# A change to a kernel

A Trainium2 kernel in Tile for eight cores. Each change is traced through the code before it is run; then its result is given, and at the end why.

## The inputs

From the reference program:

~~~python
D_MODEL = 1024
BATCH = 1
SEQ = 256
DEPTH = 2
GROUP_HEADS = 4
HEAD_DIM = 64
GROUP_WIDTH = GROUP_HEADS * HEAD_DIM
N_GROUPS = 4
D_MIX = N_GROUPS * GROUP_WIDTH
BLOCK = 128
RET_CHUNK = 128
MLA_Q_RANK = 256
MLA_KV_RANK = 128
MLA_NOPE = 64
MLA_ROPE = 32
MLA_V = 64
ROPE_BASE = 10000.0
FORGET_BIAS_INIT = 4.0
PEER_HEADS = 8
PEER_KEYS = 128
PEER_EXPERTS = PEER_KEYS * PEER_KEYS
PEER_HALF = 128
PEER_QDIM = 2 * PEER_HALF
PEER_TOPK = 16
PEER_CHUNK = 128
EPS = 1e-6
IN_SPLITS = (GROUP_WIDTH,) * 4 + (GROUP_WIDTH,) * 3 + (GROUP_HEADS,) + (GROUP_WIDTH,) * 3 + (MLA_Q_RANK, MLA_KV_RANK, MLA_ROPE)
D_IN = sum(IN_SPLITS)
kernel_name = 'hybrid_ret_fox_sb_mla_peer'
_drawn_inputs = setup_float32
def setup_float32(seed: int = 0) -> dict:
    key = jax.random.key(0)
    ks = jax.random.split(key, 16)
    f32 = jnp.float32
    def normal(k, shape, scale):
        return jax.random.normal(k, shape, f32) * scale
    def gain(k, shape):
        return 1.0 + 0.02 * jax.random.normal(k, shape, f32)
    return {
        'x': normal(ks[0], (BATCH, SEQ, D_MODEL), 1.0),
        'norm_mix': gain(ks[1], (DEPTH, D_MODEL)),
        'w_in': normal(ks[2], (DEPTH, D_MODEL, D_IN), D_MODEL ** -0.5),
        'b_forget': FORGET_BIAS_INIT + 0.5 * jax.random.normal(ks[3], (DEPTH, GROUP_HEADS), f32),
        'norm_cq': gain(ks[4], (DEPTH, MLA_Q_RANK)),
        'norm_ckv': gain(ks[5], (DEPTH, MLA_KV_RANK)),
        'w_uq': normal(ks[6], (DEPTH, MLA_Q_RANK, GROUP_HEADS * (MLA_NOPE + MLA_ROPE)), MLA_Q_RANK ** -0.5),
        'w_ukv': normal(ks[7], (DEPTH, MLA_KV_RANK, GROUP_HEADS * (MLA_NOPE + MLA_V)), MLA_KV_RANK ** -0.5),
        'head_gain': gain(ks[8], (DEPTH, D_MIX)),
        'w_out': normal(ks[9], (DEPTH, D_MIX, D_MODEL), D_MIX ** -0.5),
        'norm_ffn': gain(ks[10], (DEPTH, D_MODEL)),
        'w_query': normal(ks[11], (DEPTH, D_MODEL, PEER_HEADS * PEER_QDIM), D_MODEL ** -0.5),
        'sub_keys': normal(ks[12], (DEPTH, PEER_HEADS, 2, PEER_KEYS, PEER_HALF), PEER_HALF ** -0.5),
        'expert_u': normal(ks[13], (DEPTH, PEER_EXPERTS, D_MODEL), D_MODEL ** -0.5),
        'expert_v': normal(ks[14], (DEPTH, PEER_EXPERTS, D_MODEL), PEER_HEADS ** -0.5),
        'norm_final': gain(ks[15], (D_MODEL,)),
    }
def setup_float32(seed=0):
    import zlib
    import numpy as np
    out = dict(_drawn_inputs(seed))
    spreads = {}
    factors = {'norm_cq': 3.09, 'norm_final': 2.886}
    for name, (base, spread) in spreads.items():
        noise = np.random.default_rng([zlib.crc32(name.encode()), seed]).standard_normal(out[name].shape)
        drawn = base * np.exp(spread * noise) if base else spread * noise
        out[name] = __import__('jax').numpy.asarray(drawn.astype(out[name].dtype))
    for name, factor in factors.items():
        out[name] = (out[name] * factor).astype(out[name].dtype)
    return out
def setup_inputs():
    return {k: jnp.asarray(v).astype(jnp.bfloat16) for k, v in setup_float32(0).items()}
~~~

## The kernel

This version passes the check below. Parts that the changes do not touch are left out, as marked.

~~~python
import numpy as np
import ml_dtypes
import concourse.bass as bass
from concourse import mybir
from concourse.kernels.custom_comms.mesh import tile_mesh_allgather_device, tile_mesh_alltoall_device
BF = mybir.dt.bfloat16
F32 = mybir.dt.float32
F16 = mybir.dt.float16
I32 = mybir.dt.int32
ACT = mybir.ActivationFunctionType
OP = mybir.AluOpType
AX = mybir.AxisListType
RG = [list(range(8))]
ALL = ("core_a", "core_b", "hbm")
HD4 = ("core_a", "core_b")
EPS = 1e-6
BIG = -1e30
NC_ = 54
RQ, RK, RV, RGT, FQ, FK, FV, FF, SQ, SK, SV, CQ, CKV, KR = (
    0, 256, 512, 768, 1024, 1280, 1536, 1792, 1796, 2052, 2308, 2564, 2820, 2948)
RECTS = [(0, 1, 16), (1, 2, 8), (2, 4, 5), (4, 8, 3), (8, 16, 1)]
def input_shard_spec():
# ... lines 23 to 34 left out
def _tables():
# ... lines 36 to 40 left out
    def rope_rows(inv):
        ang = (pos[None, :] * inv[:, None]).astype(f32)
        c, s = np.cos(ang), np.sin(ang)
        return np.concatenate([c, c, -s, s], 0)
# ... lines 45 to 58 left out
        st = np.where(rel > 0, 0.0, BIG).astype(f32).reshape(2, 128, 128).transpose(1, 0, 2).reshape(128, 256)
# ... lines 60 to 66 left out
    kp = np.arange(128)
# ... lines 68 to 81 left out
    iota = np.tile(np.arange(128, dtype=f32)[None, :], (128, 1))
    c_b = np.concatenate([ident, fa, fd, iota, uneg, np.tile(code[None, :], (128, 1)),
                          np.tile((code * 16384)[None, :], (128, 1))], 1).astype(ml_dtypes.bfloat16)
    return per_f, per_b, c_f.astype(f32), c_b
def kernel(tc, ins, outs):
    nc = tc.nc
    V, S, G, T, SY = nc.vector, nc.scalar, nc.gpsimd, nc.tensor, nc.sync
# ... lines 89 to 95 left out
    own = pid % 2
    E = mybir.EngineType
# ... lines 98 to 104 left out
    ):
        def ps(shape, dt=F32):
            return pp.tile(shape, dt, tag="ps", name="ps")
        turn = [0]
        def stream():
            turn[0] += 1
            return turn[0] % 4
        def gather(out, src):
            tile_mesh_allgather_device(tc, out, src, "R p f -> S p R f", replica_groups=RG, stream=stream())
        def exchange(out, src):
            tile_mesh_alltoall_device(tc, out, src, replica_groups=RG, stream=stream())
        def f1(name):
            return kp.tile([128, 256], F32, name=name, tag="f1", bufs=6)
        x_nat = kp.tile([128, 2, 1024], BF, name="x_nat", tag="b4", bufs=3)
        xsrc = ins["x"][0].rearrange("(b p) d -> p b d", p=128)
        cb = cp.tile([128, 640 + 2 * NC_], BF, name="cb")
        vr = cp.tile([8, 128], BF, name="vr")
        vrB = cp.tile([6, 128], BF, name="vrB")
        vrC = cp.tile([8, 128], BF, name="vrC")
# ... lines 124 to 130 left out
        bfg = cp.tile([1, 2], BF, name="bfg")
        pf = cp.tile([128, 512], F32, name="pf")
        decay, ropeQ, ropeQD = pf[:, 0:256], pf[:, 256:384], pf[:, 384:512]
        cf = cp.tile([128, 512], F32, name="cf")
        ropeK, ropeKD = cf[:, 0:256], cf[:, 256:512]
        pb = cp.tile([128, 528], BF, name="pb")
        maskb, strictT, sel = pb[:, 0:256], pb[:, 256:512], pb[:, 512:528]
        x_own = cp.tile([128, 2, 128], BF, name="x_own")
# ... lines 139 to 144 left out
        def gain_row(l, c):
            return lambda: SY.dma_start(vrC[4 + 2 * l + c:5 + 2 * l + c, :].rearrange("a (e d) -> a e d", e=2),
                                        ins["head_gain"][l:l + 1, :].rearrange("a (e f) -> a e f", e=4)[:, 2 * c:2 * c + 2, bass.ds(hd * 64, 64)])
        rows += [gain_row(l, c) for l in range(2) for c in range(2)]
        def load_tables():
            SY.dma_start(cf[:], d_cf[:, :])
            rows.pop(0)()
            SY.dma_start(pf[:], d_pf[bass.ds(pid, 1), :, :].rearrange("a p f -> (a p) f"))
            rows.pop(0)()
            SY.dma_start(pb[:], d_pb[bass.ds(pid, 1), :, :].rearrange("a p f -> (a p) f"))
            rows.pop(0)()
        def alloc_win():
            t = {}
            t["kA"] = wp.tile([128, 8, 128], BF, name="kA")
            t["kBC"] = wp.tile([128, 8, 128], BF, name="kBC")
            t["cD"] = wp.tile([128, 8, 416], BF, name="cD")
            t["v"] = wp.tile([128, 8, 256], BF, name="vw")
            t["qA"] = wp.tile([128, 8, 128], BF, name="qA")
            t["qBC"] = wp.tile([128, 8, 128], BF, name="qBC")
            t["misc"] = wp.tile([128, 8, 128], BF, name="miscw")
            t["ff"] = wp.tile([128, 8, 4], BF, name="ffw")
            t["uq"] = wp.tile([128, 2, 128], BF, name="uqw")
            t["ukv"] = wp.tile([128, 128], BF, name="ukvw")
# ... lines 168 to 170 left out
            def col(dst, base):
                return lambda: slow(SY.dma_start(dst, w[:, :, bass.ds(hd * 64 + base, 64)]))
            def misc():
                SY.dma_start(t["ff"][:], w[:, :, FF:FF + 4])
            def up():
                SY.dma_start(t["uq"][:, :, 0:96], ins["w_uq"][l].rearrange("(c p) f -> p c f", p=128))
                SY.dma_start(t["ukv"][:], ins["w_ukv"][l])
# ... lines 178 to 184 left out
        def rot_misc(t, eng):
            eng.memset(t["misc"][:, :, 0:64], 0.0)
            eng.tensor_copy(t["misc"][:, :, 64:96], t["cD"][:, :, 384:416])
            eng.tensor_copy(t["misc"][:, :, 96:112], t["cD"][:, :, 400:416])
            eng.tensor_copy(t["misc"][:, :, 112:128], t["cD"][:, :, 384:400])
            eng.tensor_copy(t["misc"][:, :, 0:1], t["ff"][:, :, bass.ds(hd, 1)])
        def rot_up(t, eng):
            eng.tensor_copy(t["uq"][:, :, 96:112], t["uq"][:, :, 80:96])
            eng.tensor_copy(t["uq"][:, :, 112:128], t["uq"][:, :, 64:80])
        def rot_qk(t, eng):
            for n in ("kA", "qA"):
                eng.tensor_copy(t[n][:, :, 64:96], t[n][:, :, 32:64])
                eng.tensor_copy(t[n][:, :, 96:128], t[n][:, :, 0:32])
        def load_wout(l):
            wo = wp.tile([128, 2, 4, 128], BF, name="wo")
            for ty in range(4):
                SY.dma_start(wo[64 * (ty % 2):64 * (ty % 2) + 64, ty // 2, :, :],
                             ins["w_out"][l, 256 * ty:256 * ty + 256, :].rearrange("(h d) c -> d h c", d=64))
            return wo
        def load_wq(l):
            wq = wp.tile([128, 8, 256], BF, name="wq")
            for c in range(2):
                slow(SY.dma_start(wq[:, 4 * c:4 * c + 4, :], ins["w_query"][l, 512 * c:512 * c + 512, :].rearrange("(k p) c -> p k c", p=128)))
            ky = wp.tile([128, 2, 128], BF, name="ky", bufs=2)
            SY.dma_start(ky[:], ins["sub_keys"][l, 0].rearrange("h n c -> n h c"))
            return wq, ky
        def make_keyT(ky):
            kt_ps = ps([128, 256], BF)
            for hf in range(2):
                T.transpose(kt_ps[:, hf * 128:hf * 128 + 128], ky[:, hf, :], ident)
            keyT = wp.tile([128, 256], F32, name="keyT", bufs=2)
            V.tensor_copy(keyT[:], kt_ps[:])
            return keyT
        chain = {"n": 0, "last": []}
        built, sumsq_at = [], []
        def slow(d):
            n = chain["n"]
            if n and len(chain["last"]) >= n:
                tc.add_manual_dep(d.ins, chain["last"][-n], mybir.DependencyInfo(
                    mybir.DependencyClass.Sync, mybir.DependencyReason.DATA), reason="prefetch pacing")
            chain["last"].append(d.ins.name)
            return d
        class Experts:
            def __init__(self, l, m0, k1):
                self.l, self.m0, self.k1, self.nd, self.nt, self.nv = l, m0, k1, 0, 0, 0
                self.uT = wp.tile([128, 8, 2048], BF, name="uT")
                self.v = wp.tile([128, 16, 1024], BF, name="vexp")
                step = 8 // (8 - k1) if k1 < 8 else 1
                self.groups = [(m, step, k1) for m in range(m0, 16, step)] if k1 < 8 else []
                self.groups += [(m, 1, 0) for m in range(m0)]
                self.order = list(range(m0, 16)) + list(range(m0))
            def u_flip(self):
                e0 = self.m0 * 128
                for k in range(self.k1):
                    SY.dma_start_transpose(self.uT[:, k, e0:], ins["expert_u"][self.l, e0:, k * 128:k * 128 + 128])
            def u_dma(self, n):
                for g in range(self.nd, min(len(self.groups), self.nd + n)):
                    m, c, k0 = self.groups[g]
                    slow(SY.dma_start(self.v[:, g, :].rearrange("p (a d) -> p a d", a=c),
                                      ins["expert_u"][self.l, m * 128:(m + c) * 128, k0 * 128:].rearrange("(a p) d -> p a d", p=128)))
                    self.nd = g + 1
            def u_tr(self, n, engines="H"):
                for g in range(self.nt, min(len(self.groups), self.nt + n)):
                    m, c, k0 = self.groups[g]
                    nk = 8 - k0
                    tp = ps([128, 8, 128], BF)
                    for a in range(c):
                        for k in range(nk):
                            T.transpose(tp[:, k * c + a, :], self.v[:, g, (a * nk + k) * 128:(a * nk + k + 1) * 128], ident)
                    dst = self.uT[:, k0:8, m * 128:(m + c) * 128]
                    src = tp[:].rearrange("p (k a) e -> p k (a e)", a=c)
                    h = nk // 2
                    if engines[g % len(engines)] == "A":
                        S.activation(dst, src, ACT.Copy)
                    else:
                        V.tensor_copy(dst[:, 0:h], src[:, 0:h])
                        S.activation(dst[:, h:nk], src[:, h:nk], ACT.Copy)
                    self.nt = g + 1
            def v_dma(self, n):
                for m in (list(range(len(self.groups), 16)) + list(range(len(self.groups))))[self.nv:self.nv + n]:
                    slow(SY.dma_start(self.v[:, m, :], ins["expert_v"][self.l, m * 128:m * 128 + 128, :]))
                self.nv = min(16, self.nv + n)
# ... lines 267 to 279 left out
        ones_b = cp.tile([128, 128], BF, name="ones_b")
        V.memset(ones_b[:], 1.0)
        ones_f = cp.tile([128, 128], F32, name="ones_f")
        V.memset(ones_f[:], 1.0)
        neg1_f = cp.tile([128, 128], F32, name="neg1_f")
        V.memset(neg1_f[:], -1.0)
        epst = cp.tile([128, 1], F32, name="epst")
        V.memset(epst[:], EPS)
        bfs = cp.tile([1, 2], F32, name="bfs")
        zcol = cp.tile([128, 4], F32, name="zcol")
        V.memset(zcol[:], 1.0)
        ident_h = cp.tile([128, 128], F16, name="ident_h")
        V.tensor_copy(ident_h[:], ident)
        ident_f = cp.tile([128, 128], F32, name="ident_f")
        V.tensor_copy(ident_f[:], ident)
        uneg = cp.tile([128, 128], F32, name="uneg")
        V.tensor_copy(uneg[:], uneg_b)
        iota_i = cp.tile([128, 128, 8], F16, name="iota_i")
        ix = cp.tile([128, 256], I32, name="ix")
        vec = cp.tile([128, 22], F32, name="vec")
        def rsq(out, ss, n, bias):
            S.activation(out, ss, ACT.Ln, bias=bias, scale=1.0 / n)
            S.activation(out, out, ACT.Exp, scale=-0.5)
        def ln_exp_tables():
            S.preload_act_table_set("natural_log_exp_and_others")
        def warm(n):
            p = ps([128, 256]) if n else None
            for _ in range(n):
                T.matmul(p[:], ident, cb[:, 0:256], start=True, stop=True)
        def send_ss(xres):
            sq = kp.tile([128, 256], BF, name="sqx")
            S.activation(sq[:], xres[:], ACT.Square)
            p = ps([128, 2])
            for b in range(2):
                T.matmul(p[:, b:b + 1], sq[:, b * 128:b * 128 + 128], ones_b[:, 0:1], start=True, stop=True)
            s2 = kp.tile([128, 2], F32, name="s2", bufs=2)
            r2 = kp.tile([128, 8, 2], F32, name="r2", bufs=2)
            V.tensor_copy(s2[:], p[:])
            gather(r2[:].bitcast(I32), s2[:].bitcast(I32))
            return r2
        def send_x(xres, snd):
            rcv = kp.tile([128, 8, 256], F16, name="rcv", tag="rcv", bufs=2)
            gather(rcv[:], snd[:])
            return rcv, send_ss(xres)
        def spread(ss, out):
            hl = kp.tile([128, 2, 2], BF, name="hl", bufs=2)
            V.tensor_copy(hl[:, 0], ss[:])
            V.tensor_tensor(hl[:, 1], ss[:], hl[:, 0], OP.subtract)
            p = ps([128, 2, 128])
            for b in range(2):
                for q in range(2):
                    T.matmul(p[:, b, :], hl[:, q, b:b + 1].to_broadcast([128, 128]), ident, start=(q == 0), stop=(q == 1))
            lr = f1("lnr")
            S.activation(lr[:], p[:].rearrange("p a b -> p (a b)"), ACT.Ln, bias=epst[:], scale=1.0 / 1024)
            S.activation(out, lr[:], ACT.Exp, scale=-0.5)
        def sumsq(r2):
            ss = kp.tile([128, 2], F32, name="ssx", bufs=2)
            sumsq_at.append(V.tensor_reduce(ss[:], r2[:].rearrange("p r b -> p b r"), AX.X, OP.add).ins.name)
            return ss
        class Projections:
            def __init__(self, w, X):
                self.w, self.X, self.b = w, X, {}
                self.p_ckv = ps([128, 256])
                self.p = pq.tile([128, 2, 256], F32, name="px")
            def run(self, p, wt, blocks):
                blocks = [b for b in blocks if b not in self.b.setdefault(id(p), [])]
                self.b[id(p)] += blocks
                for k in range(8):
                    if len(blocks) == 2:
                        T.matmul(p.rearrange("p (b t) -> p b t", b=2), wt[:, k, :], self.X[:, :, k, :], start=(k == 0), stop=(k == 7))
                    else:
                        b = blocks[0]
                        T.matmul(p[:, b * 128:b * 128 + 128], wt[:, k, :], self.X[:, b, k, :], start=(k == 0), stop=(k == 7))
            def ckv(self, blocks=(0, 1)):
                self.a_ckv = getattr(self, "a_ckv", None) or self.p_ckv[:]
                self.run(self.a_ckv, self.w["cD"][:, :, 256:384], blocks)
            def misc(self, blocks=(0, 1)):
                self.a_misc = getattr(self, "a_misc", None) or self.p[:, 0]
                self.run(self.a_misc, self.w["misc"], blocks)
            def kbc(self, blocks=(0, 1)):
                self.a_kbc = getattr(self, "a_kbc", None) or self.p[:, 1]
                self.run(self.a_kbc, self.w["kBC"], blocks)
        def phase_a(l, X, ss, w, wo, xres, bg, pre=None):
            xq = kp.tile([128, 8, 128], F16, name="xq", tag="b2", bufs=4)
            V.tensor_copy(xq[:].unsqueeze(1), X[:, bass.ds(own, 1)])
            def projT(wt, rhs, n):
                p = ps([128, n])
                for k in range(8):
                    T.matmul(p[:], wt[:, k, :], rhs[:, k, :], start=(k == 0), stop=(k == 7))
                return p
            rrep = kp.tile([128, 256], F32, name="rrep")
            late = callable(ss)
            if not late:
                spread(ss, rrep[:])
            pre = pre or Projections(w, X)
            pre.ckv()
            p_ckv = pre.p_ckv
            p_cq = [projT(w["cD"][:, :, c * 128:c * 128 + 128], xq, 128) for c in range(2)]
            if late:
                ss = ss()
                spread(ss, rrep[:])
            rqrep = rrep[:, bass.ds(own * 128, 128)]
            ckv = kp.tile([128, 256], F16, name="ckv")
            V.tensor_tensor(ckv[:], p_ckv[:], rrep[:], OP.mult)
            sq = kp.tile([128, 256], F16, name="sq_kv")
            V.tensor_tensor(sq[:], ckv[:], ckv[:], OP.mult)
            cq = kp.tile([128, 2, 128], F16, name="cq")
            for c in range(2):
                V.tensor_tensor(cq[:, c, :], p_cq[c][:], rqrep, OP.mult)
            sqq = kp.tile([128, 2, 128], F16, name="sq_q")
            V.tensor_tensor(sqq[:], cq[:], cq[:], OP.mult)
            p_s = ps([128, 256])
            T.matmul(p_s[:], ones_b[:], sq[:], start=True, stop=True)
            rkv = f1("rkv")
            rsq(rkv[:], p_s[:], 128, epst[:])
            pre.misc()
            p_misc = pre.p[:, 0]
            p_sq = ps([128, 128])
            for c in range(2):
                T.matmul(p_sq[:], ones_b[:], sqq[:, c, :], start=(c == 0), stop=(c == 1))
            rcq = kp.tile([128, 128], F32, name="rcq")
            rsq(rcq[:], p_sq[:], 256, epst[:])
            r = kp.tile([128, 2], F32, name="rA")
            rsq(r[:], ss[:], 1024, epst[:])
            krs = f1("krs")
            G.tensor_tensor(krs[64:128, :], rrep[64:128, :], ropeKD[64:128, :], OP.mult)
            ropeQr = kp.tile([128, 128], F32, name="ropeQr")
            G.tensor_tensor(ropeQr[:], ropeQ, rqrep, OP.mult)
            ropeKr = f1("ropeKr")
            G.tensor_tensor(ropeKr[:], ropeK, rrep[:], OP.mult)
            bg(3)
            kD = kp.tile([128, 256], F16, name="kD")
            ckvn = kp.tile([128, 256], F16, name="ckvn")
            cqn = kp.tile([128, 2, 128], F16, name="cqn")
            V.scalar_tensor_tensor(ckvn[:], ckv[:], vec[:, 16 + l:17 + l], rkv[:], OP.mult, OP.mult)
            pre.kbc()
            p_kbc = pre.p[:, 1]
            ff = kp.tile([1, 3, 256], F32, name="ffrow", tag="ffrow")
            V.tensor_tensor(ff[:, 0, :], p_misc[0:1], rrep[0:1, :], OP.mult)
            for c in range(2):
                V.scalar_tensor_tensor(cqn[:, c, :], cq[:, c, :], vec[:, 12 + 2 * l + c:13 + 2 * l + c], rcq[:], OP.mult, OP.mult)
            p_kn = ps([64, 256])
            T.matmul(p_kn[:], w["ukv"][:, 0:64], ckvn[:], start=True, stop=True)
            S.activation(kD[0:64, :], p_kn[:], ACT.Copy)
            p_qbc = projT(w["qBC"], xq, 128)
            kBC = kp.tile([128, 256], F16, name="kBCa")
            V.tensor_tensor(kBC[:], p_kbc, rrep[:], OP.mult)
            V.tensor_tensor(kD[64:128, :], p_misc[64:128], krs[64:128, :], OP.mult)
            p_uq = ps([128, 128])
            for c in range(2):
                T.matmul(p_uq[:], w["uq"][:, c, :], cqn[:, c, :], start=(c == 0), stop=(c == 1))
            S.activation(ff[:, 1, :], ff[:, 0, :], ACT.Abs, bias=bfs[:, l:l + 1])
            S.activation(ff[:, 1, :], ff[:, 1, :], ACT.Exp, scale=-1.0)
            S.activation(ff[:, 1, :], ff[:, 1, :], ACT.Ln, bias=1.0)
            qBC = kp.tile([128, 128], F16, name="qBCa")
            V.scalar_tensor_tensor(qBC[:], p_qbc[:], 0.125, rqrep, OP.mult, OP.mult)
            qDp = kp.tile([128, 128], F16, name="qDp")
# ... lines 437 to 439 left out
            for b in range(2):
                T.matmul(zc[:, b, :], kBC[64:128, b * 128:b * 128 + 128], qBC[64:128, :], start=False, stop=False, skip_group_check=True)
            zf = zc[:].rearrange("p a b -> p (a b)")
            p_fd = ps([128, 128])
            T.matmul(p_fd[:], fold_d, qDp[:], start=True, stop=True)
            qD = kp.tile([128, 128], F16, name="qDa")
            S.activation(qD[:], p_fd[:], ACT.Copy)
            p_qa = projT(w["qA"], xq, 128)
            ab = f1("c_ab")
            S.activation(ab[:], zf, ACT.Abs)
            S.activation(ab[:], ab[:], ACT.Exp, scale=-1.0)
            S.activation(ab[:], ab[:], ACT.Ln, bias=1.0)
            V.tensor_scalar(ff[:, 2, :], ff[:, 0, :], bfs[:, l:l + 1], 0.0, OP.add, OP.min)
            V.tensor_tensor_scan(ff[:, 0, :], ff[:, 1, :], ff[:, 2, :], 0.0, OP.add, OP.subtract)
            sd = ps([128, 256])
            T.matmul(sd[:], ident, maskb, start=True, stop=False)
            T.matmul(sd[:], qD[:], kD[:], start=False, stop=True)
            st = kp.tile([128, 20], F32, name="st")
            V.tensor_reduce(st[:, 2:3], sd[:], AX.X, OP.max, negate=True)
            spl = f1("c_sp")
            V.scalar_tensor_tensor(spl[:], zf, 0.0, ab[:], OP.max, OP.add)
            qAp = kp.tile([128, 128], F16, name="qAp")
            V.tensor_tensor(qAp[:], p_qa[:], ropeQr[:], OP.mult)
            vv = kp.tile([128, 2, 192], F16, name="vv")
            def value(b):
                p = ps([128, 192])
                for k in range(8):
                    T.matmul(p[:], X[:, b, k, :], w["v"][:, k, 0:192], start=(k == 0), stop=(k == 7))
                return p
            bg(4)
            p_fa = ps([128, 128])
            bg(5)
            sb = ps([128, 256])
            T.matmul(sb[:], ident, maskb, start=True, stop=False)
            T.matmul(sb[:], qBC[0:64, :], kBC[0:64, :], start=False, stop=False)
            T.matmul(sb[:], ones_f[0:1, :], ff[:, 0, :], start=False, stop=True)
            p_ka = ps([128, 256])
            for k in range(8):
                T.matmul(p_ka[:].rearrange("p (b t) -> p b t", b=2), w["kA"][:, k, :], X[:, :, k, :], start=(k == 0), stop=(k == 7))
# ... lines 479 to 481 left out
            wc = kp.tile([128, 256], F16, name="c_w")
            V.tensor_reduce(st[:, 1:2], sb[:], AX.X, OP.max, negate=True)
            T.matmul(p_fa[:], fold_a, qAp[:], start=True, stop=True)
            pv = [value(0)]
            p_g = ps([128, 64])
            for k in range(8):
                T.matmul(p_g[:], xq[:, k, :], w["v"][:, k, 192:256], start=(k == 0), stop=(k == 7))
            eD = kp.tile([128, 256], F16, name="sm_e", bufs=2)
            S.activation(eD[:], sd[:], ACT.Exp, bias=st[:, 2:3], accum_out=zcol[:, 3:4])
            eB = kp.tile([128, 256], F16, name="sm_e", bufs=2)
            S.activation(eB[:], sb[:], ACT.Exp, bias=st[:, 1:2], accum_out=zcol[:, 1:2])
            qA = kp.tile([128, 128], F16, name="qAa")
            S.activation(qA[:], p_fa[:], ACT.Copy)
            S.activation(wc[:], zf, ACT.Exp)
            rq = kp.tile([128, 1], F32, name="rq")
            V.tensor_copy(rq[:], r[:, bass.ds(own, 1)])
            kA = kp.tile([128, 256], F16, name="kAa")
            V.tensor_tensor(kA[:], p_ka[:], ropeKr[:], OP.mult)
            sa = ps([128, 2, 128])
            for b in range(2):
                T.matmul(sa[:, b, :], kA[:, b * 128:b * 128 + 128], qA[:], start=True, stop=True)
            def tr_e(e):
                tp = ps([128, 2, 128], F16)
                for b in range(2):
                    T.transpose(tp[:, b, :], e[:, b * 128:b * 128 + 128], ident_h[:])
                eT = kp.tile([128, 2, 128], F16, name="sm_eT", bufs=2)
                V.tensor_copy(eT[:], tp[:])
                return eT
            g = kp.tile([128, 4, 64], F32, name="gate", tag="f1", bufs=6)
            V.tensor_scalar(g[:, 0, :], p_g[:], rq[:], None, OP.mult)
            V.tensor_scalar(g[:, 1, :], g[:, 0, :], -80.0, None, OP.max)
            S.activation(g[:, 2, :], g[:, 1, :], ACT.Exp, scale=-1.0)
            eDT = tr_e(eD)
            bg(6)
            pv.append(value(1))
            wa = kp.tile([128, 256], F16, name="a_w")
            V.tensor_tensor(wa[:], sa[:].rearrange("p a b -> p (a b)"), decay, OP.mult)
            S.activation(vv[:, 0, :], pv[0][:], ACT.Copy, scale=r[:, 0:1])
            S.activation(vv[:, 1, :], pv[1][:], ACT.Copy, scale=r[:, 1:2])
            eBT = tr_e(eB)
            p_vd = ps([128, 2, 64])
            for b in range(2):
                T.matmul(p_vd[:, b, :], ckvn[:, b * 128:b * 128 + 128], w["ukv"][:, 64:128], start=True, stop=True)
            vD = kp.tile([128, 2, 64], F16, name="vD")
            S.activation(vD[:], p_vd[:], ACT.Copy)
            O1 = ps([128, 2, 64])
            O2 = ps([128, 2, 64])
            for b in range(2):
# ... lines 530 to 535 left out
            O_a = kp.tile([128, 64], F32, name="O_a")
            V.tensor_reduce(st[:, 3:4], O1[:, 0, :], AX.X, OP.add)
            for b in range(2):
                T.matmul(O2[:, 1, :], eDT[:, b, :], vD[:, b, :], start=(b == 0), stop=(b == 1))
            for b in range(2):
                T.matmul(O2[:, 0, :], eBT[:, b, :], vv[:, b, 64:128], start=(b == 0), stop=(b == 1))
            S.activation(osq[:, 128:192], O1[:, 1, :], ACT.Square, accum_out=st[:, 10:11])
            V.tensor_scalar(st[:, 3:4], st[:, 3:4], 1.0 / 64, None, OP.mult)
            V.tensor_scalar(O_a[:], O1[:, 0, :], st[:, 3:4], None, OP.subtract)
            V.tensor_scalar(g[:, 2, :], g[:, 2, :], 1.0, None, OP.add)
            V.reciprocal(g[:, 3, :], g[:, 2, :])
            V.tensor_tensor(g[:, 3, :], g[:, 3, :], g[:, 0, :], OP.mult)
            bg(1)
            S.activation(osq[:, 192:256], O2[:, 1, :], ACT.Square, accum_out=st[:, 11:12])
            S.activation(osq[:, 64:128], O2[:, 0, :], ACT.Square, accum_out=st[:, 9:10])
            S.activation(osq[:, 0:64], O_a[:], ACT.Square, accum_out=st[:, 8:9])
            V.tensor_tensor(st[:, 8:12], st[:, 8:12], st[:, 12:16], OP.add)
            V.tensor_tensor(O_a[:], O_a[:], g[:, 3, :], OP.mult)
            rsq(st[:, 4:8], st[:, 8:12], 64, 0.0)
            y = kp.tile([128, 4, 64], F16, name="y")
# ... lines 556 to 562 left out
            ysnd = kp.tile([128, 256], F16, name="ysnd")
# ... lines 564 to 569 left out
            yall = kp.tile([128, 8, 256], F16, name="yall", tag="b4", bufs=3)
            gather(yall[:], ysnd[:])
            bg(2)
            xgn = f1("xgn")
            V.tensor_scalar(xgn[:], xres[:], vec[:, 9 + l:10 + l], None, OP.mult)
            warm(16 if l else 0)
# ... lines 576 to 582 left out
            snd = kp.tile([128, 256], F16, name="snd", bufs=2)
# ... lines 584 to 587 left out
        def phase_c(l, X, r2, wq, keyT, ex, xres, bg, ship):
            uT = ex.uT
            r = kp.tile([128, 2], F32, name="rC")
            bg(0)
            qT = kp.tile([128, 2, 256], F32, name="qT", tag="b2", bufs=4)
            sc = [None, None]
            def query(hf):
                p = ps([128, 256])
                for k in range(8):
                    T.matmul(p[:], wq[:, k, hf * 128:hf * 128 + 128], X[:, k, :], start=(k == 0), stop=(k == 7))
                S.activation(qT[:, hf, :], p[:], ACT.Copy)
            def scores(b):
                sc[b] = ps([128, 2, 128])
                for hf in range(2):
                    T.matmul(sc[b][:, hf, :], qT[:, hf, b * 128:b * 128 + 128], keyT[:, hf * 128:hf * 128 + 128], start=True, stop=True)
# ... lines 603 to 606 left out
            rrep = kp.tile([128, 256], F16, name="rrb")
# ... lines 608 to 611 left out
            hn = kp.tile([128, 8, 256], F16, name="hn", tag="b4", bufs=3)
            act = kp.tile([128, 16, 256], F16, name="act")
            def mm1(m, h=None):
                h = h or hn
                p = ps([128, 2, 256])
                for i in range(2):
                    for k in range(8):
                        T.matmul(p[:, i, :], uT[:, k, (m + i) * 128:(m + i) * 128 + 128], h[:, k, :], start=(k == 0), stop=(k == 7))
                return p
            def gelu(m, p):
                S.activation(act[:, m:m + 2, :], p[:], ACT.Gelu)
            s_i = kp.tile([128, 2, 2, 128], F32, name="s_i", tag="b2", bufs=4)
            s_r = kp.tile([128, 2, 2, 128], F32, name="s_r", tag="b2", bufs=4)
            top = kp.tile([128, 2, 2, 16], F32, name="top")
            tidx = kp.tile([128, 2, 2, 16], I32, name="tidx")
            tif = kp.tile([128, 2, 2, 16], F32, name="tif")
            cs = kp.tile([128, 2, NC_], F32, name="cs")
            ke = kp.tile([128, 2, NC_], F32, name="ke")
            best = kp.tile([128, 2, 16], F32, name="best")
            c2 = kp.tile([128, 2, NC_], F32, name="c2")
            gx = kp.tile([128, 2, NC_], F32, name="gx")
            kk = kp.tile([128, 2, 2, NC_], F32, name="kk")
            k2 = kp.tile([128, 2, 2, NC_], F32, name="k2")
            tk = kp.tile([128, 2, 2, 16], F32, name="tk")
            dc = kp.tile([128, 2, 16], F32, name="dc")
            ki = kp.tile([128, 2, 4, 16], I32, name="ki")
            zs = kp.tile([128, 4], F32, name="zs")
            lst = kp.tile([128, 2, 16, 3], F16, name="lst")
            lall = [None, None]
            def rects(eng, dst, src, b):
                o = 0
                for (a0, a1, nb) in RECTS:
                    na = a1 - a0
                    eng.tensor_tensor(
                        dst[:, b, o:o + na * nb].rearrange("p (a c) -> p a c", a=na),
                        src[:, b, 0, a0:a1].unsqueeze(2).to_broadcast([128, na, nb]),
                        src[:, b, 1, 0:nb].unsqueeze(1).to_broadcast([128, na, nb]), OP.add)
                    o += na * nb
            def first_a(b):
                V.scalar_tensor_tensor(s_i[:, b].rearrange("p b c -> p (b c)").bitcast(I32),
                                       sc[b][:].rearrange("p b c -> p (b c)").bitcast(I32), -128, ix[:], OP.bitwise_and, OP.bitwise_or)
                for hf in range(2):
                    V.max(top[:, b, hf, 0:8], s_i[:, b, hf, :])
# ... lines 655 to 667 left out
            def second_level(b):
                V.max(best[:, b, 0:8], cs[:, b, :])
                V.match_replace(c2[:, b, :], best[:, b, 0:8], cs[:, b, :], -3e38)
                V.max(best[:, b, 8:16], c2[:, b, :])
            def third_level(b):
# ... lines 673 to 691 left out
                lall[b] = kp.tile([128, 8, 48], F16, name="lall", bufs=2)
                gather(lall[b][:], lst[:, b].rearrange("p a c -> p (a c)"))
            gr = [None, None]
            def select(b):
                p = ps([128, 3, 16])
                lv = lall[b][:].rearrange("p h (k c) -> p (h k) c", c=3)
                for q in range(3):
                    T.matmul(p[:, q, :], lv[:, :, q], sel, start=True, stop=True)
                sl = kp.tile([128, 3, 16], F16, name="sl", bufs=2)
                V.tensor_copy(sl[:], p[:])
                return sl
            gsv = [None, None]
            def build_g(b, sl, t0):
                if t0 == 0:
                    gsv[b] = kp.tile([128, 8, 16, 16], F16, name="gs", tag="b4", bufs=3)
                gs = gsv[b]
                J = kp.tile([128, 128, 8], F16, name="J", bufs=2)
                A0 = kp.tile([128, 128, 8], F16, name="A0", bufs=1)
                A = kp.tile([128, 128, 8], F16, name="A", bufs=2)
                def bc(q):
                    return sl[:, q, t0:t0 + 8].unsqueeze(1).to_broadcast([128, 128, 8])
# ... lines 713 to 721 left out
                if t0 == 8:
                    gr[b] = kp.tile([128, 8, 256], F16, name="gr", bufs=2)
                    exchange(gr[b][:], gs[:].rearrange("p s i t -> p s (i t)"))
            def weigh(b):
                gv = gr[b][:].rearrange("p r (i t) -> p i r t", i=16)
                for m in (4, 8, 12, 0):
                    a = act[:, m:m + 4, b * 128:b * 128 + 128].rearrange("p i (r t) -> p i r t", r=8)
                    V.tensor_tensor(a, a, gv[:, m:m + 4], OP.mult)
            orc = [None, None]
            osum = [None, None]
            def mm2(b, hooks=()):
                osn = kp.tile([128, 1024], F16, name="osn", tag="b2", bufs=4)
# ... lines 734 to 743 left out
                orc[b] = kp.tile([128, 8, 128], F16, name="orc", tag="b2", bufs=4)
# ... lines 745 to 782 left out
            def rest():
                build_g(1, s1, 0)
                build_g(1, s1, 8)
                weigh(1)
# ... lines 787 to 792 left out
        X0 = kp.tile([128, 2, 8, 128], F16, name="X0", tag="b4", bufs=3)
        ss0 = kp.tile([128, 2], F32, name="ss0")
        junk = kp.tile([128, 1024], BF, name="junk", tag="b2", bufs=4)
# ... lines 796 to 815 left out
        ex = Experts(0, 4, 4)
# ... lines 817 to 825 left out
        xres = kp.tile([128, 256], F32, name="xres")
# ... lines 827 to 848 left out
        fo = kp.tile([128, 2, 8, 128], BF, name="fo", tag="b4", bufs=3)
        xT = cp.tile([128, 2, 128], F32, name="xT")
        grep = cp.tile([128, 128], F32, name="grep")
        def to_tokens():
            p = ps([128, 3, 128])
            for b in range(2):
                T.transpose(p[:, b, :], xres[:, b * 128:b * 128 + 128], ident_f[:])
            T.matmul(p[:, 2, :], vec[:, 11:12].to_broadcast([128, 128]), ident_f[:], start=True, stop=True)
            S.activation(xT[:], p[:, 0:2], ACT.Copy)
            S.activation(grep[:], p[:, 2], ACT.Copy)
        def finish(b, orc):
# ... lines 860 to 862 left out
            xs = kp.tile([128, 128], F32, name="xs", bufs=2)
            V.tensor_tensor(xs[:], p[:], xT[:, b], OP.add)
            sq = kp.tile([128, 128], F32, name="sqf", bufs=1)
            fs = kp.tile([128, 130], F16, name="fs", bufs=2)
            fr = kp.tile([128, 8, 130], F16, name="fr", tag="b2", bufs=4)
# ... lines 868 to 871 left out
        def write_out(b):
            fr = fin[b]
            ss = kp.tile([128, 1], F32, name="ssf", bufs=2)
            V.tensor_reduce(ss[:], fr[:, :, 128:130].bitcast(F32).rearrange("p r b -> p b r"), AX.X, OP.add)
            r = kp.tile([128, 1], F32, name="rF", bufs=2)
            rsq(r[:], ss[:], 1024, epst[:])
            V.tensor_scalar(fo[:, b], fr[:, :, 0:128], r[:, 0:1], None, OP.mult)
            SY.dma_start(outs[0][0, b * 128:b * 128 + 128, :], fo[:, b].rearrange("p k c -> p (k c)"))
        fin = [None, None]
        nxt = {}
# ... lines 882 to 885 left out
        def next_weights():
            nxt["w"] = alloc_win()
            for f in win_loads(1, nxt["w"]):
                f()
            nxt["wo"] = load_wout(1)
            nxt["wq"], nxt["ky"] = load_wq(1)
# ... lines 892 to 914 left out
        xnext = kp.tile([128, 2, 8, 128], F16, name="rcv", tag="rcv", bufs=2)
        snext = kp.tile([128, 2, 128], F16, name="snd", bufs=2)
        sqn = kp.tile([128, 256], BF, name="sqn")
        s2n = kp.tile([128, 2], F32, name="s2n")
        r2n = kp.tile([128, 8, 2], F32, name="r2n")
        def ship(b, orc):
# ... lines 921 to 923 left out
            c = slice(b * 128, b * 128 + 128)
            V.tensor_tensor(xres[:, c], p[:], xres[:, c], OP.add)
            V.scalar_tensor_tensor(snext[:, b], p[:], vec[:, 8:9], nxt["xg"][:, c], OP.mult, OP.add)
            gather(xnext[:, b], snext[:, b])
            S.activation(sqn[:, c], xres[:, c], ACT.Square)
            if b == 1:
                warm(2)
# ... lines 931 to 935 left out
        phase_c(0, rcv, r2, wq, keyT, ex, xres, bg_c0, ship)
        w, wo, wq = nxt["w"], nxt["wo"], nxt["wq"]
        chain["n"] = 3
        ex = Experts(1, 4, 8)
        ex.u_flip()
        ex.u_dma(4)
        ex.v_dma(6)
        warm(4)
        def bg_a1(n):
            if n == 2:
                ex.u_tr(2)
                nxt["keyT"] = make_keyT(nxt["ky"])
        snd = phase_a(1, xnext, lambda: sumsq(r2n), w, wo, xres, bg_a1, nxt["pre"])
        rcv, r2 = send_x(xres, snd)
        ex.u_tr(2)
        to_tokens()
        warm(1)
        def bg_c1(n):
            if n == 4:
                chain["last"] += [built[-1]] * chain["n"]
                ex.v_dma(16)
# ... lines 957 to 960 left out
~~~

## The check

Each version is built for the chip and then run in the instruction-level simulator with its race detector on. The run must end, and the outputs must be finite and agree with the reference within bounds. A version can fail by a data race, a semaphore race, a deadlock, NaN or inf, wrong values, a read of memory that it has not written, or a refusal by the build. The simulator fills memory that was never written with NaN and refuses most reads of bytes that still belong to an earlier tile. Tile gives a tile its slot at its first write; tiles of one tag take their slots in the order in which the code first writes them, while other ready work may be reordered; a deadlock over slots is found when the kernel is built.

## Change 1, to the kernel above

~~~diff
--- before.py
+++ after.py
@@ -359,9 +359,17 @@
             def kbc(self, blocks=(0, 1)):
                 self.a_kbc = getattr(self, "a_kbc", None) or self.p[:, 1]
                 self.run(self.a_kbc, self.w["kBC"], blocks)
+            def ahead(self, name, n):
+                p = ps([128, n])
+                for k in range(8):
+                    if name == "v":
+                        T.matmul(p[:], self.X[:, 0, k, :], self.w["v"][:, k, 0:n], start=(k == 0), stop=(k == 7))
+                    else:
+                        T.matmul(p[:], self.w[name][:, k, :], self.X[:, 0, k, :], start=(k == 0), stop=(k == 7))
+                self.b[name] = kp.tile([128, n], F16, name="ahead")
+                S.activation(self.b[name][:], p[:], ACT.Copy)
         def phase_a(l, X, ss, w, wo, xres, bg, pre=None):
             xq = kp.tile([128, 8, 128], F16, name="xq", tag="b2", bufs=4)
-            V.tensor_copy(xq[:].unsqueeze(1), X[:, bass.ds(own, 1)])
             def projT(wt, rhs, n):
                 p = ps([128, n])
                 for k in range(8):
@@ -369,15 +377,41 @@
                 return p
             rrep = kp.tile([128, 256], F32, name="rrep")
             late = callable(ss)
-            if not late:
-                spread(ss, rrep[:])
             pre = pre or Projections(w, X)
-            pre.ckv()
             p_ckv = pre.p_ckv
-            p_cq = [projT(w["cD"][:, :, c * 128:c * 128 + 128], xq, 128) for c in range(2)]
+            r = kp.tile([128, 2], F32, name="rA")
             if late:
+                pre.ckv()
                 ss = ss()
                 spread(ss, rrep[:])
+                V.tensor_copy(xq[:].unsqueeze(1), X[:, bass.ds(own, 1)])
+                rsq(r[:], ss[:], 1024, epst[:])
+            else:
+                V.tensor_copy(xq[:].unsqueeze(1), X[:, bass.ds(own, 1)])
+                spread(ss, rrep[:])
+                pre.ckv()
+            p_cq = [projT(w["cD"][:, :, c * 128:c * 128 + 128], xq, 128) for c in range(2)]
+            def gate_proj():
+                p = ps([128, 64])
+                for k in range(8):
+                    T.matmul(p[:], xq[:, k, :], w["v"][:, k, 192:256], start=(k == 0), stop=(k == 7))
+                return p
+            def gate_in():
+                V.tensor_copy(rq[:], r[:, bass.ds(own, 1)])
+                V.tensor_scalar(g[:, 0, :], p_g[:], rq[:], None, OP.mult)
+                V.tensor_scalar(g[:, 1, :], g[:, 0, :], -80.0, None, OP.max)
+            def gate_out():
+                V.tensor_scalar(g[:, 2, :], g[:, 2, :], 1.0, None, OP.add)
+                V.reciprocal(g[:, 3, :], g[:, 2, :])
+                V.tensor_tensor(g[:, 3, :], g[:, 3, :], g[:, 0, :], OP.mult)
+            g = kp.tile([128, 4, 64], F32, name="gate")
+            rq = kp.tile([128, 1], F32, name="rq")
+            qBC = kp.tile([128, 128], F16, name="qBCa")
+            qAp = kp.tile([128, 128], F16, name="qAp")
+            ropeQr = kp.tile([128, 128], F32, name="ropeQr")
+            ropeKr = f1("ropeKr")
+            vv = kp.tile([128, 2, 192], F16, name="vv")
+            kA = kp.tile([128, 256], F16, name="kAa")
             rqrep = rrep[:, bass.ds(own * 128, 128)]
             ckv = kp.tile([128, 256], F16, name="ckv")
             V.tensor_tensor(ckv[:], p_ckv[:], rrep[:], OP.mult)
@@ -388,6 +422,14 @@
                 V.tensor_tensor(cq[:, c, :], p_cq[c][:], rqrep, OP.mult)
             sqq = kp.tile([128, 2, 128], F16, name="sq_q")
             V.tensor_tensor(sqq[:], cq[:], cq[:], OP.mult)
+            G.tensor_tensor(ropeQr[:], ropeQ, rqrep, OP.mult)
+            if late:
+                p_qbc = projT(w["qBC"], xq, 128)
+                p_g = gate_proj()
+                p_qa = projT(w["qA"], xq, 128)
+                V.scalar_tensor_tensor(qBC[:], p_qbc[:], 0.125, rqrep, OP.mult, OP.mult)
+                gate_in()
+                V.tensor_tensor(qAp[:], p_qa[:], ropeQr[:], OP.mult)
             p_s = ps([128, 256])
             T.matmul(p_s[:], ones_b[:], sq[:], start=True, stop=True)
             rkv = f1("rkv")
@@ -399,14 +441,16 @@
                 T.matmul(p_sq[:], ones_b[:], sqq[:, c, :], start=(c == 0), stop=(c == 1))
             rcq = kp.tile([128, 128], F32, name="rcq")
             rsq(rcq[:], p_sq[:], 256, epst[:])
-            r = kp.tile([128, 2], F32, name="rA")
-            rsq(r[:], ss[:], 1024, epst[:])
+            if late:
+                S.activation(g[:, 2, :], g[:, 1, :], ACT.Exp, scale=-1.0)
+            else:
+                rsq(r[:], ss[:], 1024, epst[:])
             krs = f1("krs")
             G.tensor_tensor(krs[64:128, :], rrep[64:128, :], ropeKD[64:128, :], OP.mult)
-            ropeQr = kp.tile([128, 128], F32, name="ropeQr")
-            G.tensor_tensor(ropeQr[:], ropeQ, rqrep, OP.mult)
-            ropeKr = f1("ropeKr")
             G.tensor_tensor(ropeKr[:], ropeK, rrep[:], OP.mult)
+            if late:
+                G.tensor_tensor(kA[:, 0:128], pre.b["kA"][:], ropeKr[:, 0:128], OP.mult)
+                G.tensor_scalar(vv[:, 0, :], pre.b["v"][:], r[:, 0:1], None, OP.mult)
             bg(3)
             kD = kp.tile([128, 256], F16, name="kD")
             ckvn = kp.tile([128, 256], F16, name="ckvn")
@@ -421,7 +465,8 @@
             p_kn = ps([64, 256])
             T.matmul(p_kn[:], w["ukv"][:, 0:64], ckvn[:], start=True, stop=True)
             S.activation(kD[0:64, :], p_kn[:], ACT.Copy)
-            p_qbc = projT(w["qBC"], xq, 128)
+            if not late:
+                p_qbc = projT(w["qBC"], xq, 128)
             kBC = kp.tile([128, 256], F16, name="kBCa")
             V.tensor_tensor(kBC[:], p_kbc, rrep[:], OP.mult)
             V.tensor_tensor(kD[64:128, :], p_misc[64:128], krs[64:128, :], OP.mult)
@@ -431,8 +476,8 @@
             S.activation(ff[:, 1, :], ff[:, 0, :], ACT.Abs, bias=bfs[:, l:l + 1])
             S.activation(ff[:, 1, :], ff[:, 1, :], ACT.Exp, scale=-1.0)
             S.activation(ff[:, 1, :], ff[:, 1, :], ACT.Ln, bias=1.0)
-            qBC = kp.tile([128, 128], F16, name="qBCa")
-            V.scalar_tensor_tensor(qBC[:], p_qbc[:], 0.125, rqrep, OP.mult, OP.mult)
+            if not late:
+                V.scalar_tensor_tensor(qBC[:], p_qbc[:], 0.125, rqrep, OP.mult, OP.mult)
             qDp = kp.tile([128, 128], F16, name="qDp")
             V.scalar_tensor_tensor(qDp[:], p_uq[:], 96.0 ** -0.5, ropeQD, OP.mult, OP.mult)
             zc = ps([128, 2, 128])
@@ -444,7 +489,8 @@
             T.matmul(p_fd[:], fold_d, qDp[:], start=True, stop=True)
             qD = kp.tile([128, 128], F16, name="qDa")
             S.activation(qD[:], p_fd[:], ACT.Copy)
-            p_qa = projT(w["qA"], xq, 128)
+            if not late:
+                p_qa = projT(w["qA"], xq, 128)
             ab = f1("c_ab")
             S.activation(ab[:], zf, ACT.Abs)
             S.activation(ab[:], ab[:], ACT.Exp, scale=-1.0)
@@ -458,9 +504,8 @@
             V.tensor_reduce(st[:, 2:3], sd[:], AX.X, OP.max, negate=True)
             spl = f1("c_sp")
             V.scalar_tensor_tensor(spl[:], zf, 0.0, ab[:], OP.max, OP.add)
-            qAp = kp.tile([128, 128], F16, name="qAp")
-            V.tensor_tensor(qAp[:], p_qa[:], ropeQr[:], OP.mult)
-            vv = kp.tile([128, 2, 192], F16, name="vv")
+            if not late:
+                V.tensor_tensor(qAp[:], p_qa[:], ropeQr[:], OP.mult)
             def value(b):
                 p = ps([128, 192])
                 for k in range(8):
@@ -475,17 +520,19 @@
             T.matmul(sb[:], ones_f[0:1, :], ff[:, 0, :], start=False, stop=True)
             p_ka = ps([128, 256])
             for k in range(8):
-                T.matmul(p_ka[:].rearrange("p (b t) -> p b t", b=2), w["kA"][:, k, :], X[:, :, k, :], start=(k == 0), stop=(k == 7))
+                if late:
+                    T.matmul(p_ka[:, 128:256], w["kA"][:, k, :], X[:, 1, k, :], start=(k == 0), stop=(k == 7))
+                else:
+                    T.matmul(p_ka[:].rearrange("p (b t) -> p b t", b=2), w["kA"][:, k, :], X[:, :, k, :], start=(k == 0), stop=(k == 7))
             T.matmul(zc[:, 1, :], uneg[:], spl[:, 128:256], start=False, stop=False, skip_group_check=True)
             T.matmul(zc[:, 0, :], neg1_f[:], spl[:, 128:256], start=False, stop=False, skip_group_check=True)
             T.matmul(zc[:, 0, :], uneg[:], spl[:, 0:128], start=False, stop=True, skip_group_check=True)
             wc = kp.tile([128, 256], F16, name="c_w")
             V.tensor_reduce(st[:, 1:2], sb[:], AX.X, OP.max, negate=True)
             T.matmul(p_fa[:], fold_a, qAp[:], start=True, stop=True)
-            pv = [value(0)]
-            p_g = ps([128, 64])
-            for k in range(8):
-                T.matmul(p_g[:], xq[:, k, :], w["v"][:, k, 192:256], start=(k == 0), stop=(k == 7))
+            pv = [None if late else value(0)]
+            if not late:
+                p_g = gate_proj()
             eD = kp.tile([128, 256], F16, name="sm_e", bufs=2)
             S.activation(eD[:], sd[:], ACT.Exp, bias=st[:, 2:3], accum_out=zcol[:, 3:4])
             eB = kp.tile([128, 256], F16, name="sm_e", bufs=2)
@@ -493,10 +540,10 @@
             qA = kp.tile([128, 128], F16, name="qAa")
             S.activation(qA[:], p_fa[:], ACT.Copy)
             S.activation(wc[:], zf, ACT.Exp)
-            rq = kp.tile([128, 1], F32, name="rq")
-            V.tensor_copy(rq[:], r[:, bass.ds(own, 1)])
-            kA = kp.tile([128, 256], F16, name="kAa")
-            V.tensor_tensor(kA[:], p_ka[:], ropeKr[:], OP.mult)
+            c0 = 128 if late else 0
+            V.tensor_tensor(kA[:, c0:], p_ka[:, c0:], ropeKr[:, c0:], OP.mult)
+            if late:
+                gate_out()
             sa = ps([128, 2, 128])
             for b in range(2):
                 T.matmul(sa[:, b, :], kA[:, b * 128:b * 128 + 128], qA[:], start=True, stop=True)
@@ -507,18 +554,20 @@
                 eT = kp.tile([128, 2, 128], F16, name="sm_eT", bufs=2)
                 V.tensor_copy(eT[:], tp[:])
                 return eT
-            g = kp.tile([128, 4, 64], F32, name="gate", tag="f1", bufs=6)
-            V.tensor_scalar(g[:, 0, :], p_g[:], rq[:], None, OP.mult)
-            V.tensor_scalar(g[:, 1, :], g[:, 0, :], -80.0, None, OP.max)
-            S.activation(g[:, 2, :], g[:, 1, :], ACT.Exp, scale=-1.0)
+            if not late:
+                gate_in()
+                S.activation(g[:, 2, :], g[:, 1, :], ACT.Exp, scale=-1.0)
             eDT = tr_e(eD)
             bg(6)
             pv.append(value(1))
             wa = kp.tile([128, 256], F16, name="a_w")
             V.tensor_tensor(wa[:], sa[:].rearrange("p a b -> p (a b)"), decay, OP.mult)
-            S.activation(vv[:, 0, :], pv[0][:], ACT.Copy, scale=r[:, 0:1])
+            if not late:
+                S.activation(vv[:, 0, :], pv[0][:], ACT.Copy, scale=r[:, 0:1])
             S.activation(vv[:, 1, :], pv[1][:], ACT.Copy, scale=r[:, 1:2])
             eBT = tr_e(eB)
+            if not late:
+                gate_out()
             p_vd = ps([128, 2, 64])
             for b in range(2):
                 T.matmul(p_vd[:, b, :], ckvn[:, b * 128:b * 128 + 128], w["ukv"][:, 64:128], start=True, stop=True)
@@ -540,11 +589,7 @@
             for b in range(2):
                 T.matmul(O2[:, 0, :], eBT[:, b, :], vv[:, b, 64:128], start=(b == 0), stop=(b == 1))
             S.activation(osq[:, 128:192], O1[:, 1, :], ACT.Square, accum_out=st[:, 10:11])
-            V.tensor_scalar(st[:, 3:4], st[:, 3:4], 1.0 / 64, None, OP.mult)
-            V.tensor_scalar(O_a[:], O1[:, 0, :], st[:, 3:4], None, OP.subtract)
-            V.tensor_scalar(g[:, 2, :], g[:, 2, :], 1.0, None, OP.add)
-            V.reciprocal(g[:, 3, :], g[:, 2, :])
-            V.tensor_tensor(g[:, 3, :], g[:, 3, :], g[:, 0, :], OP.mult)
+            V.scalar_tensor_tensor(O_a[:], st[:, 3:4].to_broadcast([128, 64]), -1.0 / 64, O1[:, 0, :], OP.mult, OP.add)
             bg(1)
             S.activation(osq[:, 192:256], O2[:, 1, :], ACT.Square, accum_out=st[:, 11:12])
             S.activation(osq[:, 64:128], O2[:, 0, :], ACT.Square, accum_out=st[:, 9:10])
@@ -572,7 +617,7 @@
             bg(2)
             xgn = f1("xgn")
             V.tensor_scalar(xgn[:], xres[:], vec[:, 9 + l:10 + l], None, OP.mult)
-            warm(16 if l else 0)
+            warm(12 if l else 0)
             p = ps([128, 2, 128])
             n = 0
             for c in range(2):
@@ -927,20 +972,19 @@
             gather(xnext[:, b], snext[:, b])
             S.activation(sqn[:, c], xres[:, c], ACT.Square)
             if b == 1:
-                warm(2)
+                nxt["pre"].ahead("kA", 128)
                 p = ps([128, 2])
                 for q in range(2):
                     T.matmul(p[:, q:q + 1], sqn[:, q * 128:q * 128 + 128], ones_b[:, 0:1], start=True, stop=True)
                 V.tensor_copy(s2n[:], p[:])
                 gather(r2n[:].bitcast(I32), s2n[:].bitcast(I32))
+                nxt["pre"].ahead("v", 192)
         phase_c(0, rcv, r2, wq, keyT, ex, xres, bg_c0, ship)
         w, wo, wq = nxt["w"], nxt["wo"], nxt["wq"]
         chain["n"] = 3
         ex = Experts(1, 4, 8)
         ex.u_flip()
         ex.u_dma(4)
-        ex.v_dma(6)
-        warm(4)
         def bg_a1(n):
             if n == 2:
                 ex.u_tr(2)
~~~

### Trace

**Step 1. Hunks in order.**
- `ahead`: a `ps` PSUM tile, 8 matmuls over block 0, and an F16 tile `[128, n]` named "ahead" kept in `self.b[name]`.
- `phase_a` head: the `xq` copy, `spread`, `pre.ckv` and `p_cq` are reordered; `r` moves up. Helpers `gate_proj`, `gate_in`, `gate_out` appear, and `g` leaves tag `f1`.
- Late branch: `p_qbc`, `p_g`, `p_qa`, `qBC`, `qAp` and the gate exponential come earlier; `ropeQr` moves up for both layers.
- GpSimd writes `kA[:, 0:128]` and `vv[:, 0, :]` from the "ahead" tiles.
- `p_ka` covers only columns 128:256 when late; `value(0)` is skipped.
- `O_a` becomes one `scalar_tensor_tensor`; `warm(16)` becomes `warm(12)`.
- `ship`: `warm(2)` becomes `ahead("kA", 128)`; `ahead("v", 192)` is added after the `r2n` gather.
- Layer 1: `ex.v_dma(6)` and `warm(4)` are removed.

**Step 2. Keys of `self.b`.** `run` uses `self.b.setdefault(id(p), [])`, with integer keys; `ahead` uses strings. No clash. `pre.b["kA"]` is read only under `late`. Layer 1 passes `lambda: sumsq(r2n)` and `nxt["pre"]`. Layer 0's call is left out; its `ss0` is a tile, which fits the other branch.

**Step 3. Inputs of `ahead`.** It runs in `ship` at `b == 1`. `self.X[:, 0, k, :]` needs block 0, which `gather(xnext[:, b], ...)` wrote at `b == 0`. `nxt["pre"]`, and `rot_qk` for the layer-1 `kA`, stand in left-out lines. Nothing printed between `phase_c(0, ...)` and `phase_a(1, ...)` does either, so both are traced inside `phase_c(0)`; whether before `ship(1)` is not visible. The verdict cannot use that.

**Step 4. Does the second "ahead" tile overwrite the first?** Both share a tag; the default `bufs` of `kp` is in a left-out line. With two slots nothing waits. With one slot, the ACT write of the v tile must wait for the release of the kA tile, whose only reader is `G.tensor_tensor(kA[:, 0:128], pre.b["kA"][:], ropeKr[:, 0:128], OP.mult)`. Tile tracks that release, so there is no overwrite.

**Step 5. Can that wait form a cycle?** Under one slot, the v copy waits for the GpSimd multiply, which needs `ropeKr`, which needs `rrep`, which comes from `spread(ss)`, from `sumsq(r2n)`, from the gather. None reads the v tile; its first reader, `G.tensor_scalar(vv[:, 0, :], pre.b["v"][:], ...)`, follows the kA multiply on GpSimd. ACT must do the Ln and Exp of `spread` before the delayed copy; that is other ready work, which Tile may place first. No cycle on ACT.

The v result also holds one `ps` slot meanwhile. Later `ps` first writes, in order: the `spread` tile, `p_cq` twice, `p_qbc`, `p_g`, `p_qa`, `p_s`. The `spread` tile is freed by Ln. `p_ckv` and `p_cq` are freed by VectorE once `rrep` exists. `p_qbc` is freed by `qBC`, `p_g` by `gate_in` (needs `r`, now computed right after `spread`), and `p_qa` by `qAp` (needs `ropeQr`, issued on GpSimd before the multiply). `p_s` feeds `rkv`. None waits on the v copy, so a held slot only narrows the rotation.

**Step 6. Tag `f1`.** Its slot is taken at first write, so the early `ropeKr = f1("ropeKr")` changes no order: `lnr`, `rkv`, `krs`, `ropeKr`, `c_ab`, `c_sp`. Removing `gate` leaves one claimant fewer among six. `xq` in `b2` is still written before any later `b2` tile.

**Step 7. Bytes.** "gate" adds 4·64·4 = 1024 bytes per partition; "ahead" adds 384 bytes per slot. The total cannot be formed, since allocations are left out.

**Step 8. Late values.** `ahead("kA")` gives feature-by-token for tokens 0:128, matching `kA[:, 0:128]` and `ropeKr[:, 0:128]`. `ahead("v")` gives token-by-feature, 192 wide; scaling by `r[:, 0:1]` is what the removed ACT copy did. Projections of 1024 terms with weights of spread 1/32 stay near the scale of X, so F16 neither overflows nor loses more than the F16 operands around it.

**Step 9. Unwritten PSUM in `p_ka`?** Matmuls write `p_ka[:, 128:256]` with `start=(k == 0)`. The reader uses `c0 = 128`: `V.tensor_tensor(kA[:, c0:], p_ka[:, c0:], ...)`. The unwritten half is not read. With `late` false, `c0` is 0 and the full write stands. `pv[0]` is `None` only when its ACT reader is skipped.

**Step 10. Gate chain.** Late: `gate_in` writes `g[:, 0]` and `g[:, 1]`; ACT writes `g[:, 2]`; `gate_out` follows the `kA` multiply. Not late: `rsq(r)`, `gate_in`, the exponential, then `gate_out` after `tr_e(eB)`. Both precede `V.tensor_tensor(O_a[:], O_a[:], g[:, 3, :], OP.mult)`. `p_g`, captured by the closure, is bound before either call.

**Step 11. `O_a`.** `st[:, 3:4]` times −1/64 plus `O1[:, 0, :]` is the old mean subtraction. One tensor input is in PSUM, the other in SBUF, within the limit the Trainium skill's PSUM page sets for VectorE (at most one PSUM tensor input). Lines 556 to 562 are left out; no printed line reads the scaled mean again.

**Step 12. GpSimd operands.** `kA`, `pre.b["kA"]`, `ropeKr`, `vv`, `pre.b["v"]` and `r` are all in SBUF, so the Trainium skill's PSUM rule forbidding GpSimd there is not touched. VectorE writes the other half of `kA` and ACT the other half of `vv`; the matmul readers get dependencies on both writers.

**Step 13. Removed `v_dma(6)`.** `Experts(1, 4, 8)` has four groups, so the slot order is 4..15, then 0..3. The six removed loads filled 4..9. In `bg_c1(4)`, `ex.v_dma(16)` now slices from `nv = 0` and loads all 16; slots 0..3 still follow their transposes, traced by `u_tr(2)` twice. The passing code also loaded 10..15 and 0..3 only there, so a full second product had to follow it. `mm2` is left out, so an interleaving by m is not visible. The pacing appends `built[-1]` three times before the loads, and each load depends on an earlier instruction.

**Step 14. Forecast.** The riskiest access is the second "ahead" tile on a possibly single slot; the GpSimd kA multiply, which needs nothing from the v tile, closes it. The unseen place of `rot_qk` remains a residual doubt. No printed line leads to a failure, so the version is expected to pass.

Verdict before the run: it passes the check (chance of passing: 75 in 100).

### Result

The version deadlocked.

~~~text
concourse.bass_interp.DeadlockException: Deadlock detected!
Tile ahead_1451 (needed by I-1452, InstActivation from kernel.py::370) is waiting for a slot of tag 'ahead' (without tag= or offset=, a tile's tag is its name) of pool 'work' (bufs=1); all of that tag's slots are held by ahead_1430.
Tile ps_1548 (needed by I-1549, InstMatmult from kernel.py::376) is waiting for a slot of tag 'ps' (without tag= or offset=, a tile's tag is its name) of pool 'psum' (bufs=7); all of that tag's slots are held by ps_1377, ps_1442, ps_1483, ps_1494, ps_1503, ps_1530, ps_1539.
If the tiles on a line above must be live at the same time, raise bufs= for their tag or give some of them another tag.
Core 0, ins I-1489, InstActivation from kernel.py::333 deadlocked waiting for instruction I-1452, InstActivation from kernel.py::370 to start in instruction I-1489
Core 0, ins I-1490, InstActivation from kernel.py::334 deadlocked waiting for instruction I-1489, InstActivation from kernel.py::333 to complete in instruction I-1490
Core 0, ins I-1492, InstActivation from kernel.py::301 deadlocked waiting for instruction I-1490, InstActivation from kernel.py::334 to start in instruction I-1492
Core 0, ins I-1493, InstActivation from kernel.py::302 deadlocked waiting for instruction I-1492, InstActivation from kernel.py::301 to complete in instruction I-1493
Core 0, ins I-1521, InstTensorTensor from kernel.py::417 deadlocked waiting for instruction I-1490, InstActivation from kernel.py::334 to complete in instruction I-1521
Core 0, ins I-1523, InstTensorTensor from kernel.py::419 deadlocked waiting for instruction I-1521, InstTensorTensor from kernel.py::417 to complete in instruction I-1523
Core 0, ins I-1525, InstTensorTensor from kernel.py::422 deadlocked waiting for instruction I-1490, InstActivation from kernel.py::334 to complete in instruction I-1525
[cut]
~~~

## Trying a fix

Tag `ahead` has `bufs=1`: `ahead_1430`, the kA tile, holds it, while the copy I-1452 at line 370 must write `ahead_1451`, the v tile. The kA tile's only reader is the GpSimd multiply with `ropeKr`, which needs `rrep` from I-1490. I-1489, the Ln of `spread` before it, waits for I-1452 to start, so the cycle closes on ACT. Step 5 let Ln pass the copy. The `ps` line follows from it: its seven holders fit, by order, `p_ckv`, the v product, the spread tile, two `p_cq`, `p_qbc` and `p_g`; `p_qa` (line 376) is `ps_1548`. The list is cut. `name="ahead"` set it off. Both tiles are live together in this order, so the repair tried supplies two slots; separate names size each by its own width. No other printed tile shows this slip.

~~~diff
--- before.py
+++ after.py
@@ -367,5 +367,5 @@
                     else:
                         T.matmul(p[:], self.w[name][:, k, :], self.X[:, 0, k, :], start=(k == 0), stop=(k == 7))
-                self.b[name] = kp.tile([128, n], F16, name="ahead")
+                self.b[name] = kp.tile([128, n], F16, name="ahead_" + name)
                 S.activation(self.b[name][:], p[:], ACT.Copy)
         def phase_a(l, X, ss, w, wo, xres, bg, pre=None):
~~~

The v copy gets a free slot of its own, so ACT can go on to the Ln and Exp of `spread`; `rrep` then frees the `ps` tiles of `p_ckv`, `p_cq`, `p_qbc` and `p_g`. Before padding, the two tiles take 256 + 384 = 640 bytes per partition, 256 more than one shared slot. The SBUF total is not visible, and the deadlock may have hidden a fault in left-out lines. Both risks look modest. Chance of passing: 84 in 100.

The patched version passed the check.

With the renamed tile, the fault is cured: the build completes and the check passes, though the patched version was not run on a chip. No order is added and the whole change is kept; the price is SBUF, 256 bytes per partition before padding. The forecast says "`rrep` then frees" `p_g` too; `gate_in` reads it with `rq`, which comes from `r`. `bufs=2` in the same `tile()` line was another place.

## Why change 1 failed

The rule that decides comes from the message: tiles of one name share the slots of one tag, and here a later ACT instruction is held behind the earlier one that waits for the slot. Before the change no "ahead" tile existed: where `ship` now calls `ahead("kA", 128)` stood `warm(2)`, which keeps nothing in SBUF, and the key and value products of block 0 were made and read from PSUM in `phase_a`, after `spread`.

On a chip. The build stops while the instructions are being ordered, so no program exists and nothing reaches a chip.

The trace in hindsight. Step 5 went wrong. It laid out the single-slot case, then closed it with "that is other ready work, which Tile may place first. No cycle on ACT." Tile's reordering of other ready work was taken to let the Ln overtake a copy that comes earlier in the code on the same engine; here the message shows the Ln held until that copy starts.

The same step let "a held slot only narrows the rotation" rest on `rrep` and `r` being made, so the 'ps' jam was missed too. Step 14 repeated the error by closing its riskiest access with the kA multiply, which waits for `rrep`.

Step 4 left the slot count open, although explicit `bufs=2` on `hl`, `s2` and `sm_e` hinted at a default of one; the explicit `bufs=1` on `A0` and `sqf` left it uncertain. The trace named no second fault, and the patched version showed none in the check.

To carry over. When a change makes long-lived tiles that share a tag, by one name or by `tag=`, count that tag's slots. If they are fewer than the tiles that are live together, follow the last reader of the tile that holds the slot back, and check whether anything it needs sits behind the waiting tile's writer on the same engine, or waits for that writer in another way, such as through a slot that only it can free.
